# A change to a kernel

A Trainium2 kernel in raw Bass. Each change is traced through the code before it is run; then its result is given, and at the end why.

## The inputs

From the reference program:

~~~python
D_MODEL = 1024
BATCH = 1
SEQ = 256
DEPTH = 2
DEC_BATCH = 8
DEC_SEQ = 1
PAST_LEN = 2048
PAGE_SIZE = 128
D_MIX = 2 * D_MODEL
GROUP_W = D_MIX // 4
SSD_HEAD_DIM = 64
SSD_HEADS = GROUP_W // SSD_HEAD_DIM
SSD_GROUPS = 2
SSD_HPG = SSD_HEADS // SSD_GROUPS
SSD_STATE = 128
CONV_W = 4
SSD_CONV_CH = GROUP_W + 2 * SSD_GROUPS * SSD_STATE
ML_HEADS = 4
ML_HEAD_DIM = GROUP_W // ML_HEADS
MLA_HEADS = 4
MLA_NOPE = 128
MLA_ROPE = 64
MLA_V = GROUP_W // MLA_HEADS
Q_RANK = 3 * D_MODEL // 8
KV_RANK = D_MODEL // 4
ROPE_BASE = 10000.0
X_HEADS = 4
X_HEAD_DIM = GROUP_W // X_HEADS
MEM_LEN = 256
CHUNK = 128
Q_BLOCK = 128
EPS = 1e-6
IN_SIZES = (D_MIX, SSD_CONV_CH, SSD_HEADS, GROUP_W, ML_HEADS, ML_HEADS, GROUP_W, Q_RANK, KV_RANK, MLA_ROPE, GROUP_W)
D_IN = sum(IN_SIZES)
kernel_name = 'hymba_ssd_mlstm_mla_memory_decoder_step'
~~~

The reference program's inputs, by name, type and shape:

~~~text
x_prompt: float32 [1, 256, 1024]
x_sample: float32 [8, 1, 1024]
mem_prompt: float32 [1, 256, 1024]
cache_mla_latent: float32 [2, 160, 128, 256]
cache_mla_krope: float32 [2, 160, 128, 64]
cache_mem_k: float32 [2, 8, 256, 4, 128]
cache_mem_v: float32 [2, 8, 256, 4, 128]
state_ssm: float32 [2, 8, 8, 64, 128]
state_ssm_conv: float32 [2, 8, 3, 1024]
state_mlstm_C: float32 [2, 8, 4, 128, 128]
state_mlstm_n: float32 [2, 8, 4, 128]
state_mlstm_m: float32 [2, 8, 4]
state_mlstm_conv: float32 [2, 8, 3, 512]
page_table: int32 [8, 16]
norm_g: float32 [2, 1024]
w_in: float32 [2, 1024, 5328]
conv_a_w: float32 [2, 4, 1024]
conv_a_b: float32 [2, 1024]
dt_bias: float32 [2, 8]
a_log: float32 [2, 8]
d_skip: float32 [2, 8]
ssd_norm_g: float32 [2, 512]
conv_b_w: float32 [2, 4, 512]
conv_b_b: float32 [2, 512]
w_mq: float32 [2, 4, 128, 128]
w_mk: float32 [2, 4, 128, 128]
w_mv: float32 [2, 4, 128, 128]
b_i: float32 [2, 4]
b_f: float32 [2, 4]
ml_norm_g: float32 [2, 512]
q_norm_g: float32 [2, 384]
kv_norm_g: float32 [2, 256]
w_uq: float32 [2, 384, 4, 192]
w_uk: float32 [2, 256, 4, 128]
w_uv: float32 [2, 256, 4, 128]
qn_nope_g: float32 [2, 128]
qn_rope_g: float32 [2, 64]
kn_nope_g: float32 [2, 128]
kn_rope_g: float32 [2, 64]
mem_norm_g: float32 [2, 1024]
w_mem_k: float32 [2, 1024, 512]
w_mem_v: float32 [2, 1024, 512]
xk_norm_g: float32 [2, 128]
xq_norm_g: float32 [2, 128]
w_out: float32 [2, 2048, 1024]
final_norm_g: float32 [1024]
~~~

## The kernel

This version passes the check below. Parts that the changes do not touch are left out, as marked.

~~~python
import math
from contextlib import ExitStack
import numpy as np
import concourse.bass as bass
from concourse import mybir
from concourse.alu_op_type import AluOpType as ALU
F32 = mybir.dt.float32
ACT = mybir.ActivationFunctionType
LN_EXP = "natural_log_exp_and_others"
AXX = mybir.AxisListType.X
P = 128
DEPTH, D_MODEL, SEQ, NB = 2, 1024, 256, 8
T = SEQ + NB
KT = D_MODEL // P
HEADS = 4
SSD_HEADS, SSD_W = 8, 64
ROPE = 64
Q_TILES, KV_TILES = 3, 2
PAGES, PAGE, POOL = 16, 128, 160
MEM = 256
EPS = 1e-6
NEG = -1.0e30
MLA_SCALE = (P + ROPE) ** -0.5
X_SCALE = P ** -0.5
K_SCALE = P ** -0.5
CONV, GATE, KR, CQ, CKV, XQ, OG, Z = 0, 12, 13, 14, 17, 19, 23, 27
IN_TILES = 43
CT = 12
OUT_TILES, MIX_TILES = 8, 16
NORMS = 11
IN_CHUNKS = (IN_TILES + 1) // 2
FILL = IN_TILES // 4
C_NORM, C_CW, C_CB, C_SSD, C_ML, C_Q, C_KV = 0, 8, 56, 68, 72, 76, 79
C_QNN, C_QNR, C_KNN, C_KNR, C_MEM, C_XK, C_XQ, C_D = 81, 82, 83, 84, 85, 93, 94, 95
C_FIN, C_DTB, C_ALOG, C_BI, C_BF, C_M0, C_N0, C_ST = 99, 107, 108, 109, 110, 111, 119, 151
N_PAR = C_ST + CT * 3 * NB
K_ID, K_ONE, K_EPS, K_MASK, K_TRI, K_ROT, K_COS, K_SIN, K_SEL, K_EXP = (
    0, 128, 392, 393, 777, 1161, 1225, 1489, 1753, 2777)
N_CST = 3289
SLOT = 2048
CHUNKS = 38
R_MK, R_MV, R_UQ, R_MLQK, R_MLV, R_OUT = 22, 24, 26, 28, 29, 30
ROWS = 2048
ROW_B, ROW_C, ROW_K, ROW_Q, ROW_X = 0, 256, 512, 1024, 1536
MASKED_AFTER = {3: 2, 6: 3, 7: 4, 8: 5}
MASK_AFTER = {3: 2, 7: 3, 8: 4, 9: 5}
MIX_ORDER = (*range(8), *range(12, 16), *range(8, 12))
N_WIDTH = {3: 128, 4: 128, 5: 64, 6: 64, 7: 128, 8: 128}
N_PRODUCT = {3: 4, 4: 0, 5: 6, 6: 2, 7: 4, 8: 0}
N_SUMS = {3: 6, 4: 2, 5: 4, 6: 0, 7: 6, 8: 2}
S_BANK = (7, 6, 0, 1)
def spread_bank(n):
    return (0, 1, 4, 5)[n % 4] if n < 8 else n % 2
class Signal:
    def __init__(self, sem, per_layer, before=0):
        self.sem, self.per_layer, self.before = sem, per_layer, before
    def __call__(self, l, n):
        return self.sem, l * self.per_layer + (n + self.before)
def build(nc, d):
    ctx = ExitStack()
    with ctx:
        def sb(name, shape, dt=F32):
            return ctx.enter_context(nc.sbuf_tensor(name, shape, dt))
        def sig(name, per_layer=1, before=0):
            return Signal(ctx.enter_context(nc.semaphore(name)), per_layer, before)
# ... lines 66 to 68 left out
        pt = sb("pt", [P, IN_TILES, T])
# ... lines 70 to 74 left out
        states = sb("states", [P, 2, 2, 512])
        rows = sb("rows", [P, ROWS])
        scr = sb("scr", [P, 2112])
        wsm = sb("wsm", [P, 2, 1024])
        wk = sb("wk", [P, 4, 260])
        par = sb("par", [P, N_PAR])
        gates = sb("gates", [SSD_HEADS, 9, T])
        softp = sb("softp", [SSD_HEADS, 2, T])
        QR = sb("QR", [ROPE, HEADS + 1, T])
        btok = sb("btok", [P, 2, 256])
        dtmp = sb("dtmp", [P, 512])
        rsm = sb("rsm", [P, MEM])
        gsmall = sb("gsmall", [SSD_HEADS, 40])
# ... lines 88 to 95 left out
        ctxall = sb("ctxall", [P, 2, 4, NB])
        ysa = sb("ysa", [P, NB, 4])
        ysb = sb("ysb", [P, NB, 4])
        ysd = sb("ysd", [P, NB, 4])
        pre = sb("pre", [P, 3, 32])
        ssq = sb("ssq", [P, 2, PAGES, 4])
        raws = sb("raws", [P, 2, PAGES, 4])
        owns = sb("owns", [P, NB, 4])
        dens = sb("dens", [P, NB, 4])
        sx = sb("sx", [P, 2, 2, 4])
        prob = sb("prob", [P, 2, PAGES, 4])
        probx = sb("probx", [P, 2, 2, 4])
        sm = sb("sm", [P, 2, 64])
        pages = sb("pages", [1, NB * PAGES * DEPTH], mybir.dt.int32)
        ps = ctx.enter_context(nc.psum_tensor("ps", [P, 8, 512], F32))
        ident = cst[:, K_ID:K_ID + P]
        ones = cst[:, K_ONE:K_ONE + P]
        tri = cst[:, K_TRI:K_TRI + 384]
        eps = cst[:, K_EPS:K_EPS + 1]
        latb = [lat0, lat1]
        u3 = uT[:, :].rearrange("p (k t) -> p k t", k=KT)
        memk = uT[:, 0:1024]
        memv = uT[:, 1024:2048].rearrange("p (m n) -> p m n", m=2)
# ... lines 119 to 137 left out
        dec = uT[:, 0:1536].rearrange("p (u i) -> p u i", u=4)
        stm = scr[:, 768:1536].rearrange("p (u i) -> p u i", u=2)
        emm = pt[:, 8:12, 0:SEQ]
        latT = scr[:, 0:1024].rearrange("p (u g c k) -> p u g c k", u=2, g=2, c=2)
        sqd = scr[:, 1024:2048].rearrange("p (u n) -> p u n", u=2)
        asm = sm[:, 0, 0:32].rearrange("p (u i) -> p u i", u=4)
        ctxr = gates[0:4].rearrange("p a t -> p (a t)")[:, 0:NB * 256].rearrange("p (b n) -> p b n", b=NB)
        gdt, acum, wend, la, li, lf, gi, nmx, mT = (gates[:, i, :] for i in range(9))
        first, second, x_in = sig("first_loads"), sig("second_loads"), sig("x_in")
        layer_free = sig("layer_free", 4, 4)
        par_in, wsm_in, mem_in = sig("par_in", 16), sig("wsm_in", 32), sig("mem_in", 16)
        slot_in = [sig("slot0_in", 16 * CHUNKS // 2), sig("slot1_in", 16 * CHUNKS // 2)]
        slot_free = sig("slot_free", 8)
# ... lines 151 to 171 left out
        fin_mm, fin_out, fin_saved = sig("fin_mm"), sig("fin_out"), sig("fin_saved", 48)
        rows_saved = sig("rows_saved", 16)
        lat_in = [sig("lat0_in", 16 * 32 * 4), sig("lat1_in", 16 * 32 * 4)]
        mk_in, mv_in, rows_in = sig("memk_in", 16 * NB), sig("memv_in", 16 * NB), sig("rows_in", 16 * NB)
        st_in = [sig("state0_in", 32 * 4), sig("state1_in", 32 * 4)]
        st_saved = [sig("state0_saved", 32 * 4, 32), sig("state1_saved", 32 * 4, 32)]
        q_in, cr_mm, cr_out = sig("query_in", NB), sig("context_by_feature"), sig("context_ready")
        t_mm, t_sb, pair_mm = sig("latT", 8 * NB), sig("latT_sb", 8 * NB, 1), sig("pair_mm", 8 * NB, 2)
        k_mm, k_sq, k_red = sig("key_mm", PAGES * NB), sig("key_squares", PAGES * NB, 2), sig("key_sums", PAGES * NB, 2)
        k_rs, mx_in, mx_all, s_sub = sig("key_rstd", NB), sig("max_in", NB, 2), sig("max_all", NB), sig("shifted", NB)
        p_exp, p_sum, cx_mm, cx_out = sig("probs", NB), sig("prob_sums", NB), sig("context", NB, 2), sig("context_out", NB, 2)
        rows_used, memk_used, decayed, st_new = (
            sig("rows_used", NB), sig("memk_used", NB), sig("decayed", NB), sig("state_new", NB))
        ns_in, nq_mm, uv_mm, a_ready = sig("nstate_in"), sig("nstate_q"), sig("uv_mm"), sig("sample_out")
        mixed = sig("mixed", 2)
        o_mm, o_out = sig("out_mm", OUT_TILES, 2), sig("out_add", OUT_TILES, 2)
        saved, kv_saved = sig("saved", 16 * 5), sig("memory_saved", 32)
        f_rs, f_out, y_saved = sig("fin_rs"), sig("fin_norm"), sig("y_saved")
        block = ctx.enter_context(nc.Block())
        @block.sync
        def _(sp):
            sp.dma_start(memn, d["memT"]).then_inc(first.sem, 16)
            sp.dma_start(cst[:, 0:K_MASK], d["cst"][:, 0:K_MASK]).then_inc(first.sem, 16)
            sp.dma_start(xT[:, :, :], d["xT"]).then_inc(x_in.sem, 16)
            sp.dma_start(cst[:, K_MASK:], d["cst"][:, K_MASK:]).then_inc(second.sem, 16)
            sp.dma_start(pages[:, :], d["pages"]).then_inc(second.sem, 16)
            def one(name, i):
                return d[name][bass.ds(i, 1)].rearrange("o p n -> p (o n)")
            def places_of(l, b):
                return [sp.value_load(pages[0:1, bass.ds(l * (NB * PAGES) + (b * PAGES + j), 1)],
                                      min_val=0, max_val=DEPTH * POOL - 1) for j in range(PAGES)]
            def load_rotary(u, places):
                for j, page in enumerate(places):
                    half = ROPE * (j // 8)
                    sp.dma_start(kr[half:half + ROPE, u, j % 8, :], one("krope", page)).then_inc(lat_in[u].sem, 16)
            def load_latents(u, places):
                for j, page in enumerate(places):
                    sp.dma_start(latb[u][:, j, :], one("lat", page)).then_inc(lat_in[u].sem, 16)
            def load_values(l, b):
                sp.dma_start(uT[:, 1024:2048], one("memv", l * NB + b)).then_inc(mv_in.sem, 16)
            def load_states(l, b, u, k):
                sp.wait_ge(*st_saved[u](l, 32 * k))
                sp.dma_start(states[:, u, 0, :], one("ssm", l * NB + b)).then_inc(st_in[u].sem, 16)
                sp.dma_start(states[:, u, 1, :], one("mlC", l * NB + b)).then_inc(st_in[u].sem, 16)
            def load_rows(l, b):
                if type(b) is not int or b:
                    sp.wait_ge(*memk_used(l, b))
                sp.dma_start(memk, one("memk", l * NB + b)).then_inc(mk_in.sem, 16)
                if type(b) is not int or b:
                    sp.wait_ge(*rows_used(l, b))
                sp.dma_start(rows[:, :], d["rowscr"][bass.ds(b, 1), :].rearrange("o n -> (o n)")
                             .partition_broadcast(P)).then_inc(rows_in.sem, 16)
            with sp.Fori(0, DEPTH) as l:
# ... lines 225 to 229 left out
                small = one("wsm", l)
                sp.dma_start(wsm[:, :, :].rearrange("p a n -> p (a n)"), small[:, 1024:3072]).then_inc(wsm_in.sem, 16)
                sp.dma_start(wk[:, :, 2:258], small[:, 0:1024].rearrange("p (a n) -> p a n", a=4)).then_inc(wsm_in.sem, 16)
                places = places_of(l, 0)
# ... lines 234 to 249 left out
                sp.wait_ge(*r_out(l, 1))
                sp.dma_start(one("o_kr", l), QR[:, HEADS, :]).then_inc(saved.sem, 16)
                sp.wait_ge(*g_scan(l, 1))
                sp.dma_start(one("o_m", l), mT[0:4, :]).then_inc(saved.sem, 16)
# ... lines 254 to 291 left out
            def chunk(l, n, u, free, wide=2048):
                pool.wait_ge(*free)
                weights = d["weights"][bass.ds(pool.snap(CHUNKS * l + n), 1)].rearrange("o p n -> p (o n)")
                pool.dma_start(ring[:, u, 0:wide], weights[:, 0:wide]).then_inc(slot_in[u].sem, 16)
# ... lines 296 to 330 left out
        def _(pe):
            mm = nc.tensor.matmul
            def slot(l, n):
                pe.wait_ge(*slot_in[n % 2](l, 16 * (n // 2 + 1)))
                return ring[:, n % 2, :]
            def tile_mm(l, m, u, a, bank):
                w = ring[:, u, a * 1024:(a + 1) * 1024].rearrange("p (k m) -> p k m", k=KT)
                for k in range(KT):
                    if k == KT // 2:
                        pe.wait_ge(*u_ready(l, 2))
                    last = mm(ps[:, bank, 0:T], w[:, k, :], u3[:, k, :], start=k == 0, stop=k == KT - 1)
                last.then_inc(pj_mm.sem, 1)
                return last
            def sums(l, k, bank, groups, width=T):
                pe.wait_ge(*n_sq(l, k + 1))
                for i, group in enumerate(groups):
                    for j, (n, t) in enumerate(group):
                        last = mm(ps[:, bank + i, 0:width], ones[0:n, :], t, start=j == 0, stop=j == len(group) - 1)
                last.then_inc(n_ss.sem, 1)
            def heads(k, n=P):
                return [[(n, nsq[k % 2][0:n, h, :])] for h in range(4)]
# ... lines 352 to 364 left out
            def masked(l, item):
                if item >= 2:
                    pe.wait_ge(*st_out(l, item - 1))
                k, q = (xc[:, 4 + item], xc[:, 6 + item]) if item < 2 else (mlk[:, item - 2], mlq[:, item - 2])
                mm(ps[:, 6 + item % 2, 0:256], k[:, 0:P], q[:, 0:256], start=True, stop=True)
                mm(ps[:, 6 + item % 2, 256:384], k[:, P:256], q[:, P:256], start=True, stop=True
                   ).then_inc(st_mm.sem, 1)
            def spread(l, n):
                if n >= 4:
                    pe.wait_ge(*seg_out(l, n - 3 if n < 8 else n - 1))
                if n >= 10:
                    pe.wait_ge(*em_out(l, n - 9))
                h, row = (n, acum[:, 0:SEQ]) if n < 8 else (n - 8, nmx[0:4, 0:SEQ])
                k = 8 if n < 8 else 4
                sel = cst[0:k, K_SEL + h * P:K_SEL + (h + 1) * P]
                last = mm(ps[:, spread_bank(n), 0:256], sel, row, start=True, stop=True)
                if n >= 8:
                    last = mm(ps[:, n % 2, 256:512], sel, mT[0:4, 0:SEQ], start=True, stop=True)
                last.then_inc(bc_mm.sem, 1)
# ... lines 384 to 399 left out
            def turn(l, b, u, g):
                pe.wait_ge(*t_sb(l, 8 * b + g))
                for q in range(2):
                    for c in range(2):
                        last = nc.tensor.transpose(ps[:, 0, (2 * q + c) * P:(2 * q + c + 1) * P],
                                                   latb[u][:, 2 * g + q, c * P:(c + 1) * P], ident)
                last.then_inc(t_mm.sem, 1)
            def keys(l, b, u, g):
                pe.wait_ge(*t_sb(l, 8 * b + (g + 1)))
                for q in range(2):
                    j = 2 * g + q
                    pe.wait_ge(*k_sq(l, PAGES * b + (j - 1)))
                    at = 2 * u
                    for half in range(2):
                        for c in range(2):
                            last = mm(ps[:, 1 + 2 * (j % 2) + half, 0:258], latT[:, g % 2, q, c, :],
                                      wk[:, 2 * c + half, at:at + 258], start=c == 0, stop=c == 1)
                    last.then_inc(k_mm.sem, 1)
                mm(ps[:, 5 + u, 8 * g:8 * g + 8], kr[:, u, g, :],
                   qrs[:, bass.ds(b, 1), :].rearrange("p o h -> p (o h)"), start=True, stop=True).then_inc(pair_mm.sem, 1)
            def context(l, b, u):
                pe.wait_ge(*p_sum(l, b + 1))
                pe.wait_ge(*cx_out(l, b - 1))
                pe.wait_ge(*mv_in(l, 16 * b + 16))
                at = 32 * u
                mm(ps[:, 7, at:at + 8], ones, sm[:, u, 16:24], start=True, stop=True)
                for j in range(PAGES):
                    mm(ps[0:4, 7, 128:384], prob[:, u, j, :], latb[u][:, j, :], start=j == 0, stop=j == PAGES - 1)
                for h in range(HEADS):
                    for m in range(2):
                        last = mm(ps[:, 7, at + 16 + h:at + 17 + h], memv[:, m, h * P:(h + 1) * P],
                                  probx[:, u, m, h:h + 1], start=m == 0, stop=m == 1)
                last.then_inc(cx_mm.sem, 1)
            def sample(l, b, u, before, pages_next):
                if before is not None:
                    pe.wait_ge(*mx_in(l, b - 1))
                pe.wait_ge(*q_in(l, b + 1))
                for g in range(8):
                    if g < 7:
                        turn(l, b, u, g + 1)
                    elif pages_next is not None:
                        pe.wait_ge(*lat_in[1 - u](l, pages_next))
                        turn(l, b + 1, 1 - u, 0)
                    keys(l, b, u, g)
                    if g == 2 and before is not None:
                        context(l, before, 1 - u)
            pe.sem_inc(o_mm.sem, 2)
            pe.sem_inc(pair_mm.sem, 2)
            pe.sem_inc(cx_mm.sem, 2)
            pe.wait_ge(m_sq.sem, 1)
            for k in range(KT):
                last = mm(ps[:, 0, 0:MEM], ones, pt[:, k, 0:MEM], start=k == 0, stop=k == KT - 1)
            last.then_inc(m_ss.sem, 1)
# ... lines 453 to 457 left out
            with pe.Fori(0, DEPTH) as l:
                with pe.Fori(0, FILL) as i:
                    for u in range(2):
                        pe.wait_ge(*u_ready(l, 1))
                        pe.wait_ge(*slot_in[u](l, 16 * i + 16))
                        for a in range(2):
                            pe.wait_ge(*(pj_dve if a else pj_act)(l, 2 * i + (u - 1)))
                            tile_mm(l, None, u, a, 2 * u + a)
                for m in range(4 * FILL, IN_TILES):
                    if m % 2 == 0:
                        slot(l, m // 2)
                    pe.wait_ge(*(pj_dve if m % 2 else pj_act)(l, m // 2 - 1))
                    tile_mm(l, m, (m // 2) % 2, m % 2, m % 4)
                sums(l, 0, 4, [[(P, nsq[0][:, i, :]) for i in range(3)], [(P, nsq[1][:, i, :]) for i in range(2)],
# ... lines 472 to 525 left out
                def product_sums(k):
                    if k >= 5:
                        pe.wait_ge(*n_out(l, k - 1))
                    n = N_WIDTH[k]
                    sums(l, k, N_SUMS[k], [[(n, nsq[k % 2][0:n, h, :])] for h in range(2)])
# ... lines 531 to 663 left out
                pe.wait_ge(*ns_in(l, 1))
                mm(ps[:, 7, 0:32], ones, pre[:, 0, :], start=True, stop=True).then_inc(nq_mm.sem, 1)
                pe.wait_ge(*fin_out(l, 1))
                pe.wait_ge(*lat_in[0](l, 512))
# ... lines 668 to 670 left out
                    for u in (1, 0):
                        b = 2 * i + (1 if u else 2)
                        sample(l, b, u, b - 1, 512 * i + 1024)
                sample(l, NB - 1, 1, NB - 2, None)
                sums(l, 9, 0, [[(P, nsq_ssd[:, 2 * i + j, :]) for j in range(2)] for i in range(2)])
                sums(l, 10, 2, heads(1))
                def by_feature(samples):
                    for c in range(2):
                        for b in samples:
                            at = 384 + (c * NB + b) * 4
                            last = mm(ps[:, 7, at:at + 4], ctxr[:, b, c * P:(c + 1) * P], ident[0:4, 0:4], start=True, stop=True)
                    return last
                pe.wait_ge(*cx_out(l, NB - 1))
                by_feature(range(NB - 1))
                context(l, NB - 1, 1)
                pe.wait_ge(*cx_out(l, NB))
                by_feature((NB - 1,)).then_inc(cr_mm.sem, 1)
                pe.wait_ge(*cr_out(l, 1))
                for h in range(HEADS):
                    for c in range(2):
                        last = mm(ps[:, 7, 448 + h * NB:448 + (h + 1) * NB], wsm[:, 0, c * 512 + h * P:c * 512 + (h + 1) * P],
                                  ctxall[:, c, h, :], start=c == 0, stop=c == 1)
                last.then_inc(uv_mm.sem, 1)
                def out_tile(m, c):
                    pe.wait_ge(*slot_in[c](l, 8 * (m - c) + 16 * (R_OUT // 2 + 1)))
                    pe.wait_ge(*o_out(l, m - 1))
                    w = ring[:, c, :].rearrange("p (k m) -> p k m", k=MIX_TILES)
                    for i, k in enumerate(MIX_ORDER):
                        if type(m) is int and m == 0 and i == MIX_TILES - 4:
                            pe.wait_ge(*mixed(l, 2))
                        last = mm(ps[:, c, 0:T], w[:, k, :], pt[:, Z + k, :], start=i == 0, stop=i == MIX_TILES - 1)
                    last.then_inc(o_mm.sem, 1)
                def x_sum(m, start=False, stop=False):
                    pe.wait_ge(*x_sq(l, m + 1))
                    x2 = u3[:, m, :] if type(m) is int else u3[:, bass.ds(m, 1), :].rearrange("p o t -> p (o t)")
                    return mm(ps[:, 4, 0:T], ones, x2, start=start, stop=stop)
                pe.wait_ge(*mixed(l, 1))
                for m in range(4):
                    out_tile(m, m % 2)
                    if m >= 2:
                        x_sum(m - 2, start=m == 2)
                with pe.Fori(2, OUT_TILES // 2) as i:
                    for c in range(2):
                        out_tile(2 * i + c, c)
# ... lines 715 to 719 left out
        def _(act):
            fn = nc.scalar.activation
            def root(out, mean, scale=1.0):
                fn(out, mean, ACT.Ln, bias=eps[0:out.shape[0]], scale=scale)
                act.drain()
                return fn(out, out, ACT.Exp, scale=-0.5)
            def squares(l, k, parts):
                if k:
                    act.wait_ge(*n_ss(l, max(k - 1, 1)))
                for i, (rows_, first_tile, src, n) in enumerate(parts):
                    tiles, width = src.shape[1], src.shape[2]
                    last = fn(nsq[k % 2 if k else i % 2][0:rows_, first_tile:first_tile + tiles, 0:width],
                              src, ACT.Square, scale=n ** -0.5)
                last.then_inc(n_sq.sem, 1)
            def roots(l, k, out, mean, used=None):
                act.wait_ge(*n_ss(l, k + 1))
                if k:
                    act.wait_ge(*n_out(l, used or k))
                root(out, mean).then_inc(n_rs.sem, 1)
            def probs(l, h):
                act.wait_ge(*s_max(l, h + 1))
                for q in range(2):
                    last = fn(att[:, h % 4, q, :], att[:, h % 4, q, :], ACT.Exp, bias=asm[:, h % 4, q:q + 1],
                              accum_out=asm[:, h % 4, 2 + q:3 + q])
                last.then_inc(s_exp.sem, 1)
            def copy_pair(l, b, g):
                act.wait_ge(*t_mm(l, 8 * b + (g + 1)))
                act.wait_ge(*pair_mm(l, 8 * b + (g - 1)))
                fn(latT[:, g % 2], ps[:, 0, :], ACT.Copy).then_inc(t_sb.sem, 1)
            def square(l, b, j, u):
                n = PAGES * b + j
                act.wait_ge(*k_mm(l, n + 1))
                first_bank, scores_at, keys_at = 1 + 2 * (j % 2), 256 * u, 2 - 2 * u
                fn(raws[:, u, j, :].rearrange("p (a h) -> p a h", a=2),
                   ps[:, first_bank:first_bank + 2, scores_at:scores_at + 2], ACT.Copy)
                act.wait_ge(*k_red(l, n - 1))
                fn(sqd[:, j % 2, :].rearrange("p (a n) -> p a n", a=2),
                   ps[:, first_bank:first_bank + 2, keys_at:keys_at + 256], ACT.Square).then_inc(k_sq.sem, 1)
            def key_roots(l, b, u):
                act.wait_ge(*k_red(l, PAGES * b + PAGES))
                root(ssq[:, u], ssq[:, u], 1.0 / P).then_inc(k_rs.sem, 1)
            def exps(l, b, u):
                act.wait_ge(*s_sub(l, b + 1))
                fn(prob[:, u], prob[:, u], ACT.Exp, scale=MLA_SCALE)
                fn(probx[:, u], probx[:, u], ACT.Exp, scale=X_SCALE)
                fn(sm[:, u, 24:28], sm[:, u, 24:28], ACT.Exp, scale=MLA_SCALE).then_inc(p_exp.sem, 1)
            def save_states(l, b, u):
                act.wait_ge(*st_new(l, b + 1))
                for s, name in ((0, "o_ssm_s"), (1, "o_C_s")):
                    act.dma_start(d[name][bass.ds(l * NB + b, 1)].rearrange("o p n -> p (o n)"), states[:, u, s, :]
                                  ).then_inc(st_saved[u].sem, 16)
            def sample(l, b, u, before, more=True):
                if before is not None:
                    save_states(l, before, 1 - u)
                    key_roots(l, before, 1 - u)
                for g in range(8):
                    if g < 7:
                        copy_pair(l, b, g + 1)
                    elif more:
                        copy_pair(l, b + 1, 0)
                    square(l, b, 2 * g, u)
                    square(l, b, 2 * g + 1, u)
                    if g == 1 and before is not None:
                        exps(l, before, 1 - u)
# ... lines 784 to 902 left out
        def _(dve):
            tt, ts, stt = nc.vector.tensor_tensor, nc.vector.tensor_scalar, nc.vector.scalar_tensor_tensor
            red, copy = nc.vector.tensor_reduce, nc.vector.tensor_copy
            def col(i, k=P):
                return par[0:k, i:i + 1]
            def over(ap, n, axis=2):
                v = ap.unsqueeze(axis)
                shape = list(v.shape)
                shape[axis] = n
                return v.broadcast_to(shape)
            def at_b(t, b):
                return t[:, bass.ds(b, 1), :].rearrange("p o h -> p (o h)")
            def seg(l, n):
                dve.wait_ge(*bc_mm(l, n + 1))
                if n >= 4:
                    dve.wait_ge(*ry_mm(l, n - 3))
                c, op = (n, ALU.subtract) if n < 8 else (24 + n - 8, ALU.add)
                ts(dec[:, n % 4, 0:256], ps[:, spread_bank(n), 0:256], cols[:, 0, c:c + 1], 0.0, op, ALU.min)
                ts(dec[:, n % 4, 256:384], ps[:, spread_bank(n), P:256], cols[:, 1, c:c + 1], 0.0, op, ALU.min
                   ).then_inc(seg_out.sem, 1)
# ... lines 923 to 938 left out
            def divide(h):
                nc.vector.reciprocal(emm[:, h, :], emm[:, h, :])
                dve.drain()
                tt(xc[:, 8 + h, 0:SEQ], xc[:, 8 + h, 0:SEQ], emm[:, h, :], ALU.mult)
            def key_sum(l, b, u, j):
                dve.wait_ge(*k_sq(l, PAGES * b + (j + 1)))
                red(ssq[:, u, j, :], sqd[:, j % 2, :].rearrange("p (h n) -> p h n", h=4), AXX, ALU.add
                    ).then_inc(k_red.sem, 1)
# ... lines 947 to 971 left out
            def mem_scores(l, b, u):
                dve.wait_ge(*mk_in(l, 16 * b + 16))
                k = memk.rearrange("p (m n) -> p m n", m=2)
                tt(k, k, over(rows[:, ROW_X:ROW_X + 512], 2, 1), ALU.mult)
                dve.drain()
                red(sx[:, u].rearrange("p m h -> p (m h)"), memk.rearrange("p (a n) -> p a n", a=8), AXX, ALU.add
                    ).then_inc(memk_used.sem, 1)
            def softmax_max(l, b, u):
                dve.wait_ge(*k_rs(l, b + 1))
                dve.wait_ge(*pair_mm(l, 8 * b + 8))
                rot = ps[:, 5 + u, 0:64].rearrange("p (j a h) -> p a j h", a=2, h=4)
                tt(prob[:, u], raws[:, u], ssq[:, u], ALU.mult)
                dve.drain()
                s = prob[:, u].rearrange("p (a j) h -> p a j h", a=2)
                tt(s, rot, s, ALU.add)
                dve.drain()
                red(sm[:, u, 0:4], prob[:, u].rearrange("p j h -> p h j"), AXX, ALU.max)
                red(sm[:, u, 4:8], sx[:, u].rearrange("p m h -> p h m"), AXX, ALU.max).then_inc(mx_in.sem, 1)
            def softmax_shift(l, b, u):
                dve.wait_ge(*mx_all(l, b + 1))
                tt(sm[:, u, 8:12], sm[:, u, 8:12], at_b(scur, b), ALU.max)
                dve.drain()
                tt(prob[:, u], prob[:, u], over(sm[:, u, 8:12], PAGES, 1), ALU.subtract)
                tt(probx[:, u], sx[:, u], over(sm[:, u, 12:16], 2, 1), ALU.subtract)
                tt(sm[:, u, 24:28], at_b(scur, b), sm[:, u, 8:12], ALU.subtract).then_inc(s_sub.sem, 1)
            def softmax_sum(l, b, u):
                dve.wait_ge(*p_exp(l, b + 1))
                red(sm[:, u, 16:20], prob[:, u].rearrange("p j h -> p h j"), AXX, ALU.add)
                red(sm[:, u, 20:24], probx[:, u].rearrange("p m h -> p h m"), AXX, ALU.add).then_inc(p_sum.sem, 1)
            def context_out(l, b, u):
                dve.wait_ge(*cx_mm(l, b + 1))
                at = 32 * u
                own = sm[:, u, 24:28]
                copy(at_b(owns, b), own)
                tt(at_b(dens, b), ps[:, 7, at:at + 4], own, ALU.add)
                nc.vector.reciprocal(sm[:, u, 36:40], ps[:, 7, at + 4:at + 8])
                copy(ctxr[:, bass.ds(b, 1), :].rearrange("p o n -> p (o n)"), ps[0:4, 7, 128:384])
                dve.drain()
                tt(at_b(ysd, b), ps[:, 7, at + 16:at + 20], sm[:, u, 36:40], ALU.mult).then_inc(cx_out.sem, 1)
            def query(l, b, u):
                copy(wk[:, :, 258 * u:258 * u + 2], qabs[:, bass.ds(b, 1), :, :].rearrange("p o c (a h) -> p (o c a) h", a=2)
                     ).then_inc(q_in.sem, 1)
            def gated():
                by = lambda ap: ap.rearrange("p b h -> p h b")
                dve.drain()
                tt(xc[:, 8:12, SEQ:T], by(ysb[:, :, :]), pre[:, 1, :].rearrange("p (h b) -> p h b", h=4), ALU.mult)
                tt(xc[:, 0:4, SEQ:T], xc[:, 0:4, SEQ:T], over(par[:, C_D:C_D + 4], NB), ALU.mult)
                dve.drain()
                tt(xc[:, 8:12, :], xc[:, 8:12, :], pt[:, OG:OG + 4, :], ALU.mult)
                tt(xc[:, 0:4, SEQ:T], xc[:, 0:4, SEQ:T], by(ysa[:, :, :]), ALU.add)
                dve.drain()
                tt(xc[:, 0:4, :], xc[:, 0:4, :], pt[:, Z:Z + 4, :], ALU.mult).then_inc(a_ready.sem, 1)
            def sample(l, b, u, before, more=True):
                if before is not None:
                    softmax_max(l, before, 1 - u)
                for j in range(PAGES):
                    key_sum(l, b, u, j)
                    if before is not None:
                        if j == 1:
                            softmax_shift(l, before, 1 - u)
                        if j == 2 and more:
                            query(l, b + 1, 1 - u)
                        if j == 3:
                            softmax_sum(l, before, 1 - u)
                        if j == 7:
                            context_out(l, before, 1 - u)
                    elif j in (1, 3, 5, 14):
                        divide((1, 3, 5, 14).index(j))
                    if j == 6:
                        dve.wait_ge(*rows_in(l, 16 * b + 16))
                        mem_scores(l, b, u)
                    if j == 8:
                        dve.wait_ge(*decayed(l, b + 1))
                        update(l, b, u, 0)
                    if j == 10:
                        update(l, b, u, 1).then_inc(rows_used.sem, 1)
                    if j == 11 and not more:
                        gated()
# ... lines 1050 to 1053 left out
            dve.sem_inc(cx_out.sem, 2)
            dve.sem_inc(o_out.sem, 2)
            for u in range(2):
                dve.sem_inc(st_saved[u].sem, 32)
            nc.vector.memset(qrs[:, :, :], 0.0)
            dve.wait_ge(first.sem, 32)
            tt(pt[:, 0:8, 0:MEM], memn, memn, ALU.mult).then_inc(m_sq.sem, 1)
            dve.wait_ge(x_in.sem, 16)
            for k in range(KT):
                tt(u3[:, k, :], xT[:, k, :], xT[:, k, :], ALU.mult).then_inc(x_sq.sem, 1)
            with dve.Fori(0, DEPTH) as l:
                dve.wait_ge(*layer_free(l, 0))
                dve.wait_ge(*par_in(l, 16))
# ... lines 1067 to 1082 left out
                dve.wait_ge(*pj_mm(l, 42))
                copy(pt[:, 41, :], ps[:, 1, 0:T]).then_inc(pj_dve.sem, 1)
                dve.drain()
                dve.wait_ge(*pj_act(l, 22))
# ... lines 1087 to 1099 left out
                def tap(j):
                    s = 3 - j
                    if j < 2:
                        dve.drain()
                    for c in range(CT):
                        stt(xc[:, c, s:SEQ], pt[:, c, 0:SEQ - s], col(C_CW + j * CT + c), xc[:, c, s:SEQ], ALU.mult, ALU.add)
# ... lines 1106 to 1188 left out
                def att_out(h):
                    dve.wait_ge(*s_y(l, h + 1))
                    z = pt[:, Z + 12 + h if h < 4 else Z + 8 + h - 4, 0:SEQ]
                    tt(z, ps[:, 4 + h % 2, 0:SEQ], z, ALU.mult).then_inc(s_o.sem, 1)
# ... lines 1193 to 1219 left out
                dve.wait_ge(*pre_mm(l, 2))
                copy(rows[0:NB, ROW_X:ROW_X + 512], ps[0:NB, 7, :]).then_inc(pre_row.sem, 1)
                dve.wait_ge(*xc_ready(l, 1))
                tt(dtx[:, :, :], dtx[:, :, :], xc[:, 0:4, SEQ:T].rearrange("p q b -> p b q"), ALU.mult)
                dve.wait_ge(*kv_saved(l, 32))
                dve.wait_ge(*tok_mm(l, 4))
                copy(vtok, ps[:, 0:2, :]).then_inc(tok_dve.sem, 1)
                dve.wait_ge(*tok_mm(l, 5))
                x8 = lambda t, m: t[:, m, :].rearrange("p (h n) -> p h n", h=8)
# ... lines 1229 to 1241 left out
                dve.wait_ge(*pre_mm(l, 3))
                copy(rows[0:NB, 0:1536].rearrange("p (k n) -> p k n", k=3), ps[0:NB, 0:3, :]).then_inc(pre_row.sem, 1)
                def mask(item):
                    dve.wait_ge(*st_mm(l, item + 1))
                    tt(stm[:, item % 2, :], ps[:, 6 + item % 2, 0:384], tri, ALU.mult).then_inc(st_out.sem, 1)
                    dve.drain()
# ... lines 1248 to 1272 left out
                den = ps[:, 7, 0:32].rearrange("p (h b) -> p h b", h=4)
                stt(s8(1), den, -1.0, by(gb[:, 2]), ALU.mult, ALU.max)
                dve.drain()
                tt(s8(1), den, s8(1), ALU.max)
                dve.drain()
                nc.vector.reciprocal(s8(1), s8(1))
                sample(l, 0, 0, None)
                with dve.Fori(0, NB // 2 - 1) as i:
                    for u in (1, 0):
                        b = 2 * i + (1 if u else 2)
                        sample(l, b, u, b - 1)
                sample(l, NB - 1, 1, NB - 2, more=False)
                softmax_max(l, NB - 1, 1)
# ... lines 1286 to 1291 left out
                dve.wait_ge(*n_rs(l, 11))
                for c in range(4):
                    stt(xc[:, 8 + c, :], xc[:, 8 + c, :], col(C_ML + c), nrs_ml[:, c, :], ALU.mult, ALU.mult)
                dve.drain()
                tt(pt[:, Z + 4:Z + 8, :], pt[:, Z + 4:Z + 8, :], xc[:, 8:12, :], ALU.mult)
                nc.vector.reciprocal(dens[:, 0:NB - 1, :], dens[:, 0:NB - 1, :])
                context_out(l, NB - 1, 1)
                dve.drain()
                z = pt[:, Z + 12:Z + 16, SEQ:T]
                tt(z, by(ysd[:, :, :]), z, ALU.mult).then_inc(mixed.sem, 1)
                nc.vector.reciprocal(dens[:, NB - 1, :], dens[:, NB - 1, :])
                t = dtmp[:, 0:64].rearrange("p (c b h) -> p c b h", c=2, b=NB)
                tt(t, pt[:, CKV:CKV + 2, SEQ:T].unsqueeze(3).broadcast_to([P, 2, NB, 4]), over(owns[:, :, :], 2, 1), ALU.mult)
                dve.drain()
                dve.wait_ge(*cr_mm(l, 1))
                tt(t, ps[:, 7, 384:448].rearrange("p (c b h) -> p c b h", c=2, b=NB), t, ALU.add)
                dve.drain()
                tt(ctxall[:, :, :, :].rearrange("p c h b -> p c b h"), t, over(dens[:, :, :], 2, 1), ALU.mult
                   ).then_inc(cr_out.sem, 1)
                dve.wait_ge(*uv_mm(l, 1))
                z = pt[:, Z + 8:Z + 12, SEQ:T]
                tt(z, ps[:, 7, 448:480].rearrange("p (h b) -> p h b", h=4), z, ALU.mult).then_inc(mixed.sem, 1)
                dve.sem_inc(n_out.sem, 1)
                with dve.Fori(0, OUT_TILES // 2) as i:
                    for c in range(2):
                        dve.wait_ge(*o_mm(l, 2 * i + (c + 1)))
                        x = xT[:, bass.ds(2 * i + c, 1), :].rearrange("p o t -> p (o t)")
                        tt(x, ps[:, c, 0:T], x, ALU.add).then_inc(o_out.sem, 1)
                        dve.drain()
                        x2 = u3[:, bass.ds(2 * i + c, 1), :].rearrange("p o t -> p (o t)")
# ... lines 1322 to 1327 left out
INS = dict(
# ... lines 1329 to 1333 left out
OUTS = dict(
# ... lines 1335 to 1338 left out
def constants():
# ... lines 1340 to 1356 left out
    c[0:ROPE, K_COS:K_COS + T] = np.tile(np.cos(ang), (2, 1))
    c[0:ROPE, K_SIN:K_SIN + T] = np.tile(np.sin(ang), (2, 1))
# ... lines 1359 to 1363 left out
def lay_in(x):
    x = {k: np.asarray(v) for k, v in x.items()}
    L = DEPTH
    def tiles(a):
        return np.swapaxes(a.reshape(*a.shape[:-1], -1, P), -1, -2)
    def rows_(a, n=P):
        out = np.zeros((*a.shape[:-1], n, 1), np.float32)
        out[..., :a.shape[-1], 0] = a
        return out
    def cols_pad(a):
        out = np.zeros((L, P, a.shape[-1]), np.float32)
        out[:, :a.shape[1]] = a
        return out
# ... lines 1377 to 1415 left out
    first = 0
# ... lines 1417 to 1428 left out
def lay_out(r):
    L = DEPTH
# ... lines 1431 to 1450 left out
def program(nc):
    d = {}
    for name, shape in INS.items():
        dt = mybir.dt.int32 if name == "pages" else F32
        d[name] = nc.dram_tensor("in_" + name, shape, dt, kind="ExternalInput").ap()
    for name, shape in OUTS.items():
        d[name] = nc.dram_tensor(name, shape, F32, kind="ExternalOutput").ap()
    d["rowscr"] = nc.dram_tensor("rowscr", (NB, ROWS), F32, kind="Internal").ap()
    build(nc, d)
def kernel(**inputs):
    import concourse.bacc as bacc
    from concourse.bass_utils import run_bass_kernel_spmd
    nc = bacc.Bacc("TRN2", target_bir_lowering=False, num_devices=1)
    program(nc)
    r = run_bass_kernel_spmd(nc, [{"in_" + k: v for k, v in lay_in(inputs).items()}], core_ids=[0])
    return lay_out(r.results[0])
~~~

## The check

Each version is built for the chip and then run in the instruction-level simulator with its race detector on. The run must end, and the outputs must be finite and agree with the reference within bounds. A version can fail by a data race, a semaphore race, a deadlock, NaN or inf, wrong values, a read of memory that it has not written, or a refusal by the build. The simulator fills memory that was never written with NaN and refuses most reads of bytes that still belong to an earlier tile.

## Change 1, to the kernel above

~~~diff
--- before.py
+++ after.py
@@ -45,6 +45,7 @@
 MASKED_AFTER = {3: 2, 6: 3, 7: 4, 8: 5}
 MASK_AFTER = {3: 2, 7: 3, 8: 4, 9: 5}
 MIX_ORDER = (*range(8), *range(12, 16), *range(8, 12))
+MIX_EARLY = 8
 N_WIDTH = {3: 128, 4: 128, 5: 64, 6: 64, 7: 128, 8: 128}
 N_PRODUCT = {3: 4, 4: 0, 5: 6, 6: 2, 7: 4, 8: 0}
 N_SUMS = {3: 6, 4: 2, 5: 4, 6: 0, 7: 6, 8: 2}
@@ -78,7 +79,8 @@
         wsm = sb("wsm", [P, 2, 1024])
         wk = sb("wk", [P, 4, 260])
         par = sb("par", [P, N_PAR])
-        gates = sb("gates", [SSD_HEADS, 9, T])
+        gates_all = sb("gates", [P, 9, T])
+        gates = gates_all[0:SSD_HEADS]
         softp = sb("softp", [SSD_HEADS, 2, T])
         QR = sb("QR", [ROPE, HEADS + 1, T])
         btok = sb("btok", [P, 2, 256])
@@ -102,6 +104,7 @@
         raws = sb("raws", [P, 2, PAGES, 4])
         owns = sb("owns", [P, NB, 4])
         dens = sb("dens", [P, NB, 4])
+        pick = sb("pick", [P, 8])
         sx = sb("sx", [P, 2, 2, 4])
         prob = sb("prob", [P, 2, PAGES, 4])
         probx = sb("probx", [P, 2, 2, 4])
@@ -141,7 +144,7 @@
         latT = scr[:, 0:1024].rearrange("p (u g c k) -> p u g c k", u=2, g=2, c=2)
         sqd = scr[:, 1024:2048].rearrange("p (u n) -> p u n", u=2)
         asm = sm[:, 0, 0:32].rearrange("p (u i) -> p u i", u=4)
-        ctxr = gates[0:4].rearrange("p a t -> p (a t)")[:, 0:NB * 256].rearrange("p (b n) -> p b n", b=NB)
+        ctxr = gates_all[:, :, :].rearrange("p a t -> p (a t)")[:, 0:384]
         gdt, acum, wend, la, li, lf, gi, nmx, mT = (gates[:, i, :] for i in range(9))
         first, second, x_in = sig("first_loads"), sig("second_loads"), sig("x_in")
         layer_free = sig("layer_free", 4, 4)
@@ -175,7 +178,7 @@
         mk_in, mv_in, rows_in = sig("memk_in", 16 * NB), sig("memv_in", 16 * NB), sig("rows_in", 16 * NB)
         st_in = [sig("state0_in", 32 * 4), sig("state1_in", 32 * 4)]
         st_saved = [sig("state0_saved", 32 * 4, 32), sig("state1_saved", 32 * 4, 32)]
-        q_in, cr_mm, cr_out = sig("query_in", NB), sig("context_by_feature"), sig("context_ready")
+        q_in, cr_mm, cr_out = sig("query_in", NB), sig("context_by_feature", NB), sig("context_ready")
         t_mm, t_sb, pair_mm = sig("latT", 8 * NB), sig("latT_sb", 8 * NB, 1), sig("pair_mm", 8 * NB, 2)
         k_mm, k_sq, k_red = sig("key_mm", PAGES * NB), sig("key_squares", PAGES * NB, 2), sig("key_sums", PAGES * NB, 2)
         k_rs, mx_in, mx_all, s_sub = sig("key_rstd", NB), sig("max_in", NB, 2), sig("max_all", NB), sig("shifted", NB)
@@ -183,7 +186,7 @@
         rows_used, memk_used, decayed, st_new = (
             sig("rows_used", NB), sig("memk_used", NB), sig("decayed", NB), sig("state_new", NB))
         ns_in, nq_mm, uv_mm, a_ready = sig("nstate_in"), sig("nstate_q"), sig("uv_mm"), sig("sample_out")
-        mixed = sig("mixed", 2)
+        mixed = sig("mixed", 3)
         o_mm, o_out = sig("out_mm", OUT_TILES, 2), sig("out_add", OUT_TILES, 2)
         saved, kv_saved = sig("saved", 16 * 5), sig("memory_saved", 32)
         f_rs, f_out, y_saved = sig("fin_rs"), sig("fin_norm"), sig("y_saved")
@@ -421,15 +424,22 @@
                 pe.wait_ge(*p_sum(l, b + 1))
                 pe.wait_ge(*cx_out(l, b - 1))
                 pe.wait_ge(*mv_in(l, 16 * b + 16))
-                at = 32 * u
-                mm(ps[:, 7, at:at + 8], ones, sm[:, u, 16:24], start=True, stop=True)
+                mm(ps[:, 7, 16 * u:16 * u + 8], ones, sm[:, u, 16:24], start=True, stop=True)
                 for j in range(PAGES):
-                    mm(ps[0:4, 7, 128:384], prob[:, u, j, :], latb[u][:, j, :], start=j == 0, stop=j == PAGES - 1)
-                for h in range(HEADS):
-                    for m in range(2):
-                        last = mm(ps[:, 7, at + 16 + h:at + 17 + h], memv[:, m, h * P:(h + 1) * P],
-                                  probx[:, u, m, h:h + 1], start=m == 0, stop=m == 1)
+                    q = 32 * (j % 4)
+                    mm(ps[q:q + 4, 7, 128:384], prob[:, u, j, :], latb[u][:, j, :], start=j < 4, stop=j >= PAGES - 4)
+                for m in range(2):
+                    for h in range(HEADS):
+                        last = mm(ps[32 * h:32 * h + 1, 7, 384:512], probx[:, u, m, h:h + 1], memv[:, m, h * P:(h + 1) * P],
+                                  start=m == 0, stop=m == 1)
                 last.then_inc(cx_mm.sem, 1)
+            def by_feature(l, b):
+                pe.wait_ge(*cx_out(l, b + 1))
+                for c in range(3):
+                    to = 32 + 64 * (c // 2) + 4 * (NB * (c % 2) + b)
+                    last = mm(ps[:, 7, to:to + 4] if type(b) is int else ps[:, 7, bass.ds(to, 4)], ctxr[:, c * P:(c + 1) * P],
+                              pick[:, 4 * (c // 2):4 * (c // 2) + 4], start=True, stop=True)
+                last.then_inc(cr_mm.sem, 1)
             def sample(l, b, u, before, pages_next):
                 if before is not None:
                     pe.wait_ge(*mx_in(l, b - 1))
@@ -443,6 +453,8 @@
                     keys(l, b, u, g)
                     if g == 2 and before is not None:
                         context(l, before, 1 - u)
+                    if g == 4 and before is not None:
+                        by_feature(l, before)
             pe.sem_inc(o_mm.sem, 2)
             pe.sem_inc(pair_mm.sem, 2)
             pe.sem_inc(cx_mm.sem, 2)
@@ -674,38 +686,38 @@
                 sample(l, NB - 1, 1, NB - 2, None)
                 sums(l, 9, 0, [[(P, nsq_ssd[:, 2 * i + j, :]) for j in range(2)] for i in range(2)])
                 sums(l, 10, 2, heads(1))
-                def by_feature(samples):
-                    for c in range(2):
-                        for b in samples:
-                            at = 384 + (c * NB + b) * 4
-                            last = mm(ps[:, 7, at:at + 4], ctxr[:, b, c * P:(c + 1) * P], ident[0:4, 0:4], start=True, stop=True)
-                    return last
-                pe.wait_ge(*cx_out(l, NB - 1))
-                by_feature(range(NB - 1))
                 context(l, NB - 1, 1)
-                pe.wait_ge(*cx_out(l, NB))
-                by_feature((NB - 1,)).then_inc(cr_mm.sem, 1)
-                pe.wait_ge(*cr_out(l, 1))
-                for h in range(HEADS):
-                    for c in range(2):
-                        last = mm(ps[:, 7, 448 + h * NB:448 + (h + 1) * NB], wsm[:, 0, c * 512 + h * P:c * 512 + (h + 1) * P],
-                                  ctxall[:, c, h, :], start=c == 0, stop=c == 1)
-                last.then_inc(uv_mm.sem, 1)
-                def out_tile(m, c):
-                    pe.wait_ge(*slot_in[c](l, 8 * (m - c) + 16 * (R_OUT // 2 + 1)))
-                    pe.wait_ge(*o_out(l, m - 1))
+                def out_tile(m, c, first=0, end=MIX_TILES):
+                    if first == 0:
+                        pe.wait_ge(*slot_in[c](l, 8 * (m - c) + 16 * (R_OUT // 2 + 1)))
+                        pe.wait_ge(*o_out(l, m - 1))
                     w = ring[:, c, :].rearrange("p (k m) -> p k m", k=MIX_TILES)
                     for i, k in enumerate(MIX_ORDER):
+                        if not first <= i < end:
+                            continue
+                        if type(m) is int and m == 0 and i == MIX_EARLY:
+                            pe.wait_ge(*mixed(l, 2))
                         if type(m) is int and m == 0 and i == MIX_TILES - 4:
-                            pe.wait_ge(*mixed(l, 2))
+                            pe.wait_ge(*mixed(l, 3))
                         last = mm(ps[:, c, 0:T], w[:, k, :], pt[:, Z + k, :], start=i == 0, stop=i == MIX_TILES - 1)
-                    last.then_inc(o_mm.sem, 1)
+                    if end == MIX_TILES:
+                        last.then_inc(o_mm.sem, 1)
                 def x_sum(m, start=False, stop=False):
                     pe.wait_ge(*x_sq(l, m + 1))
                     x2 = u3[:, m, :] if type(m) is int else u3[:, bass.ds(m, 1), :].rearrange("p o t -> p (o t)")
                     return mm(ps[:, 4, 0:T], ones, x2, start=start, stop=stop)
                 pe.wait_ge(*mixed(l, 1))
-                for m in range(4):
+                out_tile(0, 0, 0, MIX_EARLY // 2)
+                by_feature(l, NB - 1)
+                out_tile(0, 0, MIX_EARLY // 2, MIX_EARLY)
+                pe.wait_ge(*cr_out(l, 1))
+                for h in range(HEADS):
+                    for c in range(2):
+                        last = mm(ps[:, 7, 128 + h * NB:128 + (h + 1) * NB], wsm[:, 0, c * 512 + h * P:c * 512 + (h + 1) * P],
+                                  ctxall[:, c, h, :], start=c == 0, stop=c == 1)
+                last.then_inc(uv_mm.sem, 1)
+                out_tile(0, 0, MIX_EARLY)
+                for m in range(1, 4):
                     out_tile(m, m % 2)
                     if m >= 2:
                         x_sum(m - 2, start=m == 2)
@@ -1000,14 +1012,14 @@
                 red(sm[:, u, 20:24], probx[:, u].rearrange("p m h -> p h m"), AXX, ALU.add).then_inc(p_sum.sem, 1)
             def context_out(l, b, u):
                 dve.wait_ge(*cx_mm(l, b + 1))
-                at = 32 * u
+                if type(b) is not int or b:
+                    dve.wait_ge(*cr_mm(l, b))
+                at = 16 * u
                 own = sm[:, u, 24:28]
                 copy(at_b(owns, b), own)
                 tt(at_b(dens, b), ps[:, 7, at:at + 4], own, ALU.add)
-                nc.vector.reciprocal(sm[:, u, 36:40], ps[:, 7, at + 4:at + 8])
-                copy(ctxr[:, bass.ds(b, 1), :].rearrange("p o n -> p (o n)"), ps[0:4, 7, 128:384])
-                dve.drain()
-                tt(at_b(ysd, b), ps[:, 7, at + 16:at + 20], sm[:, u, 36:40], ALU.mult).then_inc(cx_out.sem, 1)
+                nc.vector.reciprocal(at_b(ysd, b), ps[:, 7, at + 4:at + 8])
+                copy(ctxr, ps[:, 7, 128:512]).then_inc(cx_out.sem, 1)
             def query(l, b, u):
                 copy(wk[:, :, 258 * u:258 * u + 2], qabs[:, bass.ds(b, 1), :, :].rearrange("p o c (a h) -> p (o c a) h", a=2)
                      ).then_inc(q_in.sem, 1)
@@ -1057,6 +1069,8 @@
                 dve.sem_inc(st_saved[u].sem, 32)
             nc.vector.memset(qrs[:, :, :], 0.0)
             dve.wait_ge(first.sem, 32)
+            red(pick[:, 0:4], ident.rearrange("p (j r) -> p r j", j=4)[:, 0:4, :], AXX, ALU.add)
+            copy(pick[:, 4:8], ident.rearrange("p (j r) -> p r j", j=4)[:, 0, :])
             tt(pt[:, 0:8, 0:MEM], memn, memn, ALU.mult).then_inc(m_sq.sem, 1)
             dve.wait_ge(x_in.sem, 16)
             for k in range(KT):
@@ -1276,6 +1290,7 @@
                 tt(s8(1), den, s8(1), ALU.max)
                 dve.drain()
                 nc.vector.reciprocal(s8(1), s8(1))
+                nc.vector.memset(ps[:, 7, 128:512], 0.0)
                 sample(l, 0, 0, None)
                 with dve.Fori(0, NB // 2 - 1) as i:
                     for u in (1, 0):
@@ -1295,22 +1310,24 @@
                 dve.drain()
                 tt(pt[:, Z + 4:Z + 8, :], pt[:, Z + 4:Z + 8, :], xc[:, 8:12, :], ALU.mult)
                 nc.vector.reciprocal(dens[:, 0:NB - 1, :], dens[:, 0:NB - 1, :])
+                dve.drain().then_inc(mixed.sem, 1)
                 context_out(l, NB - 1, 1)
                 dve.drain()
-                z = pt[:, Z + 12:Z + 16, SEQ:T]
-                tt(z, by(ysd[:, :, :]), z, ALU.mult).then_inc(mixed.sem, 1)
                 nc.vector.reciprocal(dens[:, NB - 1, :], dens[:, NB - 1, :])
                 t = dtmp[:, 0:64].rearrange("p (c b h) -> p c b h", c=2, b=NB)
                 tt(t, pt[:, CKV:CKV + 2, SEQ:T].unsqueeze(3).broadcast_to([P, 2, NB, 4]), over(owns[:, :, :], 2, 1), ALU.mult)
                 dve.drain()
-                dve.wait_ge(*cr_mm(l, 1))
-                tt(t, ps[:, 7, 384:448].rearrange("p (c b h) -> p c b h", c=2, b=NB), t, ALU.add)
+                dve.wait_ge(*cr_mm(l, NB))
+                tt(ysd[:, :, :], ps[:, 7, 96:128].rearrange("p (b h) -> p b h", b=NB), ysd[:, :, :], ALU.mult)
+                tt(t, ps[:, 7, 32:96].rearrange("p (c b h) -> p c b h", c=2, b=NB), t, ALU.add)
                 dve.drain()
                 tt(ctxall[:, :, :, :].rearrange("p c h b -> p c b h"), t, over(dens[:, :, :], 2, 1), ALU.mult
                    ).then_inc(cr_out.sem, 1)
+                z = pt[:, Z + 12:Z + 16, SEQ:T]
+                tt(z, by(ysd[:, :, :]), z, ALU.mult).then_inc(mixed.sem, 1)
                 dve.wait_ge(*uv_mm(l, 1))
                 z = pt[:, Z + 8:Z + 12, SEQ:T]
-                tt(z, ps[:, 7, 448:480].rearrange("p (h b) -> p h b", h=4), z, ALU.mult).then_inc(mixed.sem, 1)
+                tt(z, ps[:, 7, 128:160].rearrange("p (h b) -> p h b", h=4), z, ALU.mult).then_inc(mixed.sem, 1)
                 dve.sem_inc(n_out.sem, 1)
                 with dve.Fori(0, OUT_TILES // 2) as i:
                     for c in range(2):
~~~

### Trace

1. The diff, hunk by hunk.
- `MIX_EARLY = 8` is added.
- `gates_all` is [P, 9, T] and `gates` becomes its first 8 partitions. `pick` [P, 8] is new.
- `ctxr` becomes all 128 partitions, columns 0:384 of the flattened gates. It had been 4 partitions by 8 samples by 256.
- `cr_mm` goes to 8 per layer and `mixed` to 3.
- `context`: sums go to bank 7 columns 16u:16u+8, latent contexts to four quadrants at 128:384, memory contexts to rows 32h at 384:512.
- `by_feature` runs per sample, at g == 4 and once in the tail, and writes bank 7 columns 32:128.
- The PE tail splits out tile 0 and moves the uv product to 128:160.
- `context_out` gains a wait on `cr_mm`, copies [128, 384], and leaves a reciprocal in `ysd`.
- DVE builds `pick`, memsets bank 7 128:512 per layer, and has a reordered tail.

2. Space and `gates`. A tensor with fewer partitions reserves its bytes on all of them, so `gates_all` costs nothing more. `pick` adds 32 bytes. The total cannot be formed because allocations are left out.
Does the new `ctxr` destroy live gate rows? It covers `gdt` and 120 columns of `acum`, now in rows 4 to 7 too. The old one overwrote rows 0 to 3 of those same columns: `context_out(0)` alone took 0:256, and `context_out(1)` 256:512. A compute reader of 8 heads starts at row 0 and would already have been hit, though columns 256:384 are now taken one sample earlier. Those columns hold `gdt` 256:264 and `acum` 0:120. `update` and `recur` are left out; the printed readers of `acum` (`spread`) run before the samples. `mT` starts at column 2112 and is outside. Nothing printed is hit.

3. `pick`. `ident.rearrange("p (j r) -> p r j", j=4)` has r = 0..31. Its first four r, summed over j, give 1 where p % 32 == r. The copy of r = 0 gives 1 where p == 32j. Both follow `dve.wait_ge(first.sem, 32)`, which covers `cst[:, 0:K_MASK]`. PE first reads `pick` behind a `cx_out` count, raised much later on DVE. Written in time.

4. `context`, columns and accumulation bits. For j = 0..3, q = 0, 32, 64, 96 with `start` true; j = 4..11 add; j = 12..15 stop. The Trainium skill's PSUM page says a start clears bits over the 2 KiB bank times the quadrants written, so four groups in four quadrants are independent. The memory loop has m outside: at m = 0 each h starts in its own quadrant, and at m = 1 each adds. The latent groups are finished by then. Output starts of 0/32/64/96 are legal column tiles, and M = 4 or 1 leaves the other rows' data untouched. A 256-column and a 128-column output stay in the bank.

5. What is in the rows that no matmul writes? `copy(ctxr, ps[:, 7, 128:512])` reads all 128 rows and `by_feature` contracts them, so NaN could leak through 0 times NaN. `nc.vector.memset(ps[:, 7, 128:512], 0.0)` runs every layer before the samples. In layer 1 the old values at 128:160 are thus cleared. Between it and the last copy, bank 7 sees only sums at 0:8 or 16:24, features at 32:128 and the contexts themselves. Unnamed rows remain zero.
Can the memset meet another engine in bank 7? DVE has just read `den` from the `nq_mm` product, so that matmul is complete; its wait is in left-out lines. Earlier readers of the bank had to be done before PE wrote there. PE's next printed bank 7 use is `context(0)`, behind `p_sum`, which DVE raises after the memset. Ordered.

6. `by_feature` addresses. c = 0: 32+4b, c = 1: 64+4b, c = 2: 96+4b. At b = 0 these are 32, 64, 96; at b = 3: 44, 76, 108; at b = 7: 60, 92, 124, ending at 128. The readers view 32:96 as (c b h) and 96:128 as (b h), which agrees. Feature m of head r is the sum over four quadrants, as needed. For c = 2 head h comes from row 32h. Its starts clear bits, but no group is open in bank 7. The loop form uses `bass.ds(to, 4)`, an affine expression of the counter, as other operands do.

7. Semaphore counts. `cx_out` has 2 pre-increments. `by_feature(l, b)` waits 8l+b+3, exactly after `context_out(b)`. In layer 0: b = 0 waits 3, b = 3 waits 6, b = 7 waits 10. `context_out(b)` waits `cr_mm` 8l+b: b = 1 waits 1, b = 7 waits 7, so the single `ctxr` is free again. For b = 0 in layer 1 there is no wait, but DVE passed `cr_mm(0, 8)` in the tail of layer 0. Closed both ways.

8. Is bank 7 ever shared in time? `context(b)` waits `cx_out(b-1)`, meaning sample b-2 is out. However PE issued `by_feature(b-1)` at g = 4 one sample earlier, and that waited for `context_out(b-1)`. `context_out(b)` then waits for `cx_mm`, and PE's next use is `by_feature(b)`, which waits for it. In the tail PE writes bank 0 while DVE reads bank 7. Each handover is fenced.

9. Deadlock at g == 4? PE stops after keys for j = 8, 9. DVE reaches `context_out` after key sum j = 7, which needs keys of g = 3 and the copy of `turn` 4, both issued. `softmax_sum` at j = 3 and `context` at g = 2 come earlier. Tail: `mixed` 1 is raised before `context_out(7)`, and that needs `cx_mm` of `context(7)`, already issued, and `cr_mm` 7 from sample 7. Then `by_feature(7)`, `cr_out` and `uv_mm` follow in one chain. No cycle.

10. `mixed` and out tile 0. The drain carries increment 1 after tiles Z+4..7; the PSUM page names a drain as a valid place for a standalone increment. The writes to Z..Z+3 are in left-out lines. Orders i = 0..7 read k = 0..7. i = 8 waits 2, for k = 12..15. i = 12 waits 3, for k = 8..11. Only the last piece raises `o_mm`, and the start is at i = 0 alone. Bank 0 held `sums` 9, whose roots were done before `mixed` 1 through `n_rs(l, 11)`. `by_feature` between the pieces touches another bank.

11. DVE tail values. `ysd` holds reciprocals, and a drain stands before it is multiplied by bank 7 96:128. Another drain stands before `z` uses it. `tt` has one PSUM input each time. `dens` for sample 7 is inverted after a drain, and read after further drains. The uv product starts after `cr_out`, when DVE's bank 7 reads are complete, and DVE reads 128:160 behind `uv_mm`.

12. Forecast. No fault follows from the printed lines. The riskiest new access is the copy of all 128 rows of bank 7, closed by the per-layer memset and by `cx_mm`. Residual risk sits in left-out users of `mixed` or gate rows, and in the register-addressed PSUM output. A pass is expected.

Verdict before the run: it passes the check (chance of passing: 80 in 100).

### Result

The version passed the check. It also gave the right result on a Trainium2 chip.

## Why change 1 passed

A near version failed with a data race:

~~~text
RaceCondition: Single-core race (core 0)
READ(pt) without proper synchronization with prior op WRITE(pt) which is DVE instruction #639, but this READ is only synchronized with DVE instructions through #638.
Prior Instruction I-6712 : DVE TensorTensor out=[dt.float32@pt_set+10552:[[11352, 128], [264, 4], [1, 8]]] in=[dt.float32@ysd_set:[[32, 128], [1, 4], [4, 8]], dt.float32@pt_set+10552:[[11352, 128], [264, 4], [1, 8]]] op=AluOpType.mult 
[cut]
~~~

From that version to this one:

~~~diff
--- before.py
+++ after.py
@@ -46,4 +46,5 @@
 MASK_AFTER = {3: 2, 7: 3, 8: 4, 9: 5}
 MIX_ORDER = (*range(8), *range(12, 16), *range(8, 12))
+MIX_EARLY = 8
 N_WIDTH = {3: 128, 4: 128, 5: 64, 6: 64, 7: 128, 8: 128}
 N_PRODUCT = {3: 4, 4: 0, 5: 6, 6: 2, 7: 4, 8: 0}
@@ -186,5 +187,5 @@
             sig("rows_used", NB), sig("memk_used", NB), sig("decayed", NB), sig("state_new", NB))
         ns_in, nq_mm, uv_mm, a_ready = sig("nstate_in"), sig("nstate_q"), sig("uv_mm"), sig("sample_out")
-        mixed = sig("mixed", 2)
+        mixed = sig("mixed", 3)
         o_mm, o_out = sig("out_mm", OUT_TILES, 2), sig("out_add", OUT_TILES, 2)
         saved, kv_saved = sig("saved", 16 * 5), sig("memory_saved", 32)
@@ -687,5 +688,27 @@
                 sums(l, 10, 2, heads(1))
                 context(l, NB - 1, 1)
+                def out_tile(m, c, first=0, end=MIX_TILES):
+                    if first == 0:
+                        pe.wait_ge(*slot_in[c](l, 8 * (m - c) + 16 * (R_OUT // 2 + 1)))
+                        pe.wait_ge(*o_out(l, m - 1))
+                    w = ring[:, c, :].rearrange("p (k m) -> p k m", k=MIX_TILES)
+                    for i, k in enumerate(MIX_ORDER):
+                        if not first <= i < end:
+                            continue
+                        if type(m) is int and m == 0 and i == MIX_EARLY:
+                            pe.wait_ge(*mixed(l, 2))
+                        if type(m) is int and m == 0 and i == MIX_TILES - 4:
+                            pe.wait_ge(*mixed(l, 3))
+                        last = mm(ps[:, c, 0:T], w[:, k, :], pt[:, Z + k, :], start=i == 0, stop=i == MIX_TILES - 1)
+                    if end == MIX_TILES:
+                        last.then_inc(o_mm.sem, 1)
+                def x_sum(m, start=False, stop=False):
+                    pe.wait_ge(*x_sq(l, m + 1))
+                    x2 = u3[:, m, :] if type(m) is int else u3[:, bass.ds(m, 1), :].rearrange("p o t -> p (o t)")
+                    return mm(ps[:, 4, 0:T], ones, x2, start=start, stop=stop)
+                pe.wait_ge(*mixed(l, 1))
+                out_tile(0, 0, 0, MIX_EARLY // 2)
                 by_feature(l, NB - 1)
+                out_tile(0, 0, MIX_EARLY // 2, MIX_EARLY)
                 pe.wait_ge(*cr_out(l, 1))
                 for h in range(HEADS):
@@ -694,19 +717,6 @@
                                   ctxall[:, c, h, :], start=c == 0, stop=c == 1)
                 last.then_inc(uv_mm.sem, 1)
-                def out_tile(m, c):
-                    pe.wait_ge(*slot_in[c](l, 8 * (m - c) + 16 * (R_OUT // 2 + 1)))
-                    pe.wait_ge(*o_out(l, m - 1))
-                    w = ring[:, c, :].rearrange("p (k m) -> p k m", k=MIX_TILES)
-                    for i, k in enumerate(MIX_ORDER):
-                        if type(m) is int and m == 0 and i == MIX_TILES - 4:
-                            pe.wait_ge(*mixed(l, 2))
-                        last = mm(ps[:, c, 0:T], w[:, k, :], pt[:, Z + k, :], start=i == 0, stop=i == MIX_TILES - 1)
-                    last.then_inc(o_mm.sem, 1)
-                def x_sum(m, start=False, stop=False):
-                    pe.wait_ge(*x_sq(l, m + 1))
-                    x2 = u3[:, m, :] if type(m) is int else u3[:, bass.ds(m, 1), :].rearrange("p o t -> p (o t)")
-                    return mm(ps[:, 4, 0:T], ones, x2, start=start, stop=stop)
-                pe.wait_ge(*mixed(l, 1))
-                for m in range(4):
+                out_tile(0, 0, MIX_EARLY)
+                for m in range(1, 4):
                     out_tile(m, m % 2)
                     if m >= 2:
@@ -1315,5 +1325,5 @@
                    ).then_inc(cr_out.sem, 1)
                 z = pt[:, Z + 12:Z + 16, SEQ:T]
-                tt(z, by(ysd[:, :, :]), z, ALU.mult)
+                tt(z, by(ysd[:, :, :]), z, ALU.mult).then_inc(mixed.sem, 1)
                 dve.wait_ge(*uv_mm(l, 1))
                 z = pt[:, Z + 8:Z + 12, SEQ:T]
~~~

The easiest place to break was PE's early read of tiles `Z + 12` to `Z + 15`. `MIX_ORDER` puts k = 12..15 at i = 8..11. DVE updates their sample columns in `tt(z, by(ysd[:, :, :]), z, ALU.mult)`, now late in the tail and after the `cr_out` increment. Here that write carries `.then_inc(mixed.sem, 1)`, and `pe.wait_ge(*mixed(l, 2))` stands at `i == MIX_EARLY`, which is 8. The drain supplies count 1 and the uv product count 3, awaited at i = 12 for k = 8..11.

The near version gave this write no increment and waited `mixed(l, 2)` only at i = 12. The message names the write: offset 10552 is 39 * 264 + 256, tile `Z + 12` at column `SEQ`. The reader is cut off; it is likely PE's matmul at i = 8. The latest DVE instruction it had waited for was then the `ctxall` product, through `cr_out`; the later waits for `mixed(l, 1)` and `o_out(l, -1)` name counts raised earlier on DVE. That product stands directly before the write, which fits "#638" against "#639".

The code decides the case by the rule that the wait of a reader on another engine must cover the last write of those bytes, as a count raised by that write, by a later compute instruction of the same engine or by a drain behind it does. The Trainium skill's PSUM page adds that an increment attached to an engine instruction fires on its completion. The chip run gave the right result too.

The trace in hindsight. The forecast was right. Step 10 decided it: it matched i = 8..11 to k = 12..15 and to `mixed` 2, and i = 12..15 to k = 8..11 and to `mixed` 3. Step 12 ranked the 128-row copy of bank 7 as riskier, while the near version broke at step 10's place. Step 2 rested partly on the left-out `update` and `recur`, and step 10 on left-out writes to `Z` to `Z + 3`. The pass settles, for the simulator, the doubts about left-out gate readers and about the PSUM output addressed with `bass.ds(to, 4)`; the chip run agrees in its result.

To carry over. When a producer's last write is moved behind the increment its reader used to rely on, list the reader's tiles in actual issue order and check that each is preceded by a wait that covers that tile's last write, for example one for a count raised by that write, or by a later compute instruction or drain of the same engine.
